# A change to a kernel

A Trainium2 kernel in raw Bass. Each change is traced through the code before it is run; then its result is given, and at the end why.

## The inputs

From the reference program:

~~~python
D_MODEL = 2048
BATCH = 1
SEQ = 256
DEPTH = 2
N_A_LAYERS = DEPTH // 2
N_B_LAYERS = DEPTH - N_A_LAYERS
SSM_WIDTH = D_MODEL // 2
SSM_GROUP = 16
SSM_GROUPS = SSM_WIDTH // SSM_GROUP
SSM_STATE = 64
DT_MIN = 0.001
DT_MAX = 0.1
N_HEADS = 16
HEAD_DIM = 128
N_KV_HEADS = 4
HEADS_PER_KV = N_HEADS // N_KV_HEADS
ATTN_WIDTH = N_HEADS * HEAD_DIM
KV_WIDTH = N_KV_HEADS * HEAD_DIM
N_BRANCH = 3
CMP_BLOCK = 32
CMP_STRIDE = 16
SEL_BLOCK = 64
N_SELECT = 16
WINDOW = 512
Q_BLOCK = 64
B_IN_WIDTH = ATTN_WIDTH * (1 + N_BRANCH) + N_BRANCH * N_HEADS
LN_EPS = 1e-5
DEEPNORM_ALPHA = (2 * DEPTH) ** 0.25
DEEPNORM_BETA = (8 * DEPTH) ** -0.25
MASK_VALUE = -1e30
FORCE_SCORE = 1e6
N_RET_HEADS = D_MODEL // (2 * HEAD_DIM)
N_NA_HEADS = D_MODEL // (2 * HEAD_DIM)
N_DIFF_HEADS = D_MODEL // (2 * HEAD_DIM)
N_X_HEADS = 4
X_HEAD_DIM = 128
N_MEM = 256
GRID_W = 64
NA_WIN_ROWS = 8
NA_WIN_COLS = 16
RET_CHUNK = 128
ATTN_BLOCK = 128
FFN_HIDDEN = -((-8 * D_MODEL) // (3 * 256)) * 256
def setup_inputs(seed=0):
    out = dict(first_inputs(seed))
    for name, value in second_inputs(seed + 1).items():
        if name != "x":
            out[name + "_2"] = value
    return out
def setup_inputs(seed=0):
    import zlib
    import numpy as np
    out = dict(_drawn_inputs(seed))
    spreads = {}
    factors = {'a_lam_re': 64.0,
     'a_lam_im': 48.056,
     'a_log_dt': 50.376,
     'a_b_re': 64.0,
     'a_b_im': 64.0,
     'a_c_re': 64.0,
     'a_c_im': 64.0,
     'a_b_glu': 8.0,
     'cmp_pos_k': 8.0,
     'cmp_pos_v': 8.0,
     'norm_xattn_g_2': 8.0,
     'norm_mem_g_2': 8.0,
     'norm_ffn_g_2': 2.766,
     'ret_out_g_2': 5.851,
     'na_q_g_2': 8.0,
     'na_k_g_2': 8.0,
     'na_rpb_2': 3.428,
     'diff_q_g_2': 7.781,
     'diff_k_g_2': 5.177,
     'lambda_k2_2': 3.317,
     'diff_out_g_2': 5.717,
     'xq_g_2': 8.0,
     'xk_g_2': 8.0}
    for name, (base, spread) in spreads.items():
        noise = np.random.default_rng([zlib.crc32(name.encode()), seed]).standard_normal(out[name].shape)
        drawn = base * np.exp(spread * noise) if base else spread * noise
        out[name] = jnp.asarray(drawn.astype(out[name].dtype))
    for name, factor in factors.items():
        out[name] = (out[name] * factor).astype(out[name].dtype)
    return out
~~~

## The kernel

This version passes the check below. Parts that the changes do not touch are left out, as marked.

~~~python
import math
from itertools import chain as join
from contextlib import ExitStack
import numpy as np
import concourse.bass as bass
from concourse import mybir
F32 = mybir.dt.float32
F32R = mybir.dt.float32r
ALU = mybir.AluOpType
ACT = mybir.ActivationFunctionType
AX_X = mybir.AxisListType.X
P = 128
D = 2048
T = 256
MT = T // P
# ... lines 16 to 24 left out
NH = 16
DH = 128
# ... lines 27 to 31 left out
H8 = 8
# ... lines 33 to 36 left out
XH = 4
# ... lines 38 to 40 left out
DEPTH = 2
ALPHA = (2 * DEPTH) ** 0.25
LN_EPS, RMS_EPS = 1e-5, 1e-6
SCALE = DH ** -0.5
# ... lines 45 to 61 left out
        self.eng, self.sem, self.n = eng, sem, 0
    def add(self, ins):
        ins.then_inc(self.sem, 1)
        self.n += 1
    def settle(self):
        self.eng.wait_ge(self.sem, self.n)
class Dense:
    def __init__(self, plan, src, kt, cols, blocks, chunks, style, iters=1, hidden=False, joined=False):
        self.src, self.kt, self.cols, self.blocks, self.style = src, kt, cols, blocks, style
# ... lines 71 to 93 left out
def program(nc, a, out):
    ctx = ExitStack()
    with ctx:
        def sb(name, *shape, dt=F32):
            return ctx.enter_context(nc.sbuf_tensor(name, list(shape), dt))
        def ps(name, *shape):
            return ctx.enter_context(nc.psum_tensor(name, list(shape), F32))
        def sem(name):
            return ctx.enter_context(nc.semaphore(name))
# ... lines 103 to 119 left out
        mem_kT = sb("mem_kT", P, DEPTH, XH, T)
        mem_v = sb("mem_v", P, DEPTH, MT, XH * DH)
        score = sb("score", P, 2, 512)
        probT = sb("probT", P, 2, 512)
        ident = sb("ident", P, P)
        flip = sb("flip", P, P)
        mean_of = sb("mean_of", P, P)
        causal = sb("causal", P, MT, T)
        earlier = sb("earlier", P, MT, T)
        later = causal
        time_row = earlier[:, 0, :]
# ... lines 131 to 138 left out
        colsA = sb("colsA", P, P)
# ... lines 140 to 143 left out
        lam = sb("lam", P, 8)
# ... lines 145 to 149 left out
        spare = sb("spare", P, KVH * DH)
        vcmp = spare[0:NCMP, :].rearrange("p (g d) -> p g d", g=KVH)
        rpb_pad = sb("rpb_pad", H8 * RPB_R, P)
        mark = sb("mark", P, 1)
        stats = sb("stats", P, MT, 24)
        moments = sb("moments", P, MT, 2)
        mean_sq = sb("mean_sq", P, MT)
# ... lines 157 to 162 stand in the diff
        rpb_dram = nc.dram_tensor("rpb_scratch", [H8 * RPB_R, P], F32, kind="Internal").ap()
        acc = ps("acc", P, 4, 512)
        psA = ps("psA", P, 2, 512)
        psB = ps("psB", P, 512)
        psC = ps("psC", P, 512)
        turn_banks = [psA[:, 0, :], psA[:, 1, :], psB[:, :], psC[:, :]]
        def area(at, *shape):
            n = int(np.prod(shape))
            v = arena[:, at:at + n]
            if len(shape) == 2:
                return v.rearrange("p (a b) -> p a b", a=shape[0])
            if len(shape) == 3:
                return v.rearrange("p (a b c) -> p a b c", a=shape[0], b=shape[1])
            return v
        hs = area(10752, MT, D)
        rowsA, rowsB, rowsC = area(8192, P), area(8320, P), area(8448, P)[0:64, :]
        uT, zT5, glT = (area(2048 * k, 8, T) for k in range(3))
        gT = uT
        s5_sin, s5_cos = ([area(4096 + 1024 * k + 512 * c, 2, T) for k in range(2)] for c in range(2))
        s5_work = [[area(6144 + 2048 * k + 512 * c, 2, T) for c in range(4)] for k in range(2)]
        b_raw, bbar_t = area(6144, 2, 512), area(7168, 512)
        turned_bc = [area(10240, 4, P), spare[:, :].rearrange("p (a b) -> p a b", a=4)]
        wide_bc = mem_v[:, 1].rearrange("p m d -> p (m d)")[:, 0:512].rearrange("p (a b) -> p a b", a=4)
        bbar = score
        c_raw = probT
        ln_rows = area(0, 2, D)
        kcT = area(0, KVH + 1, T)
        vcT = area(1280, KVH + 1, T)
        ksT = area(2560, KVH, T)
        kwT = area(3584, KVH, T)
        v_slc = area(4608, MT, 512)
        v_win = area(5632, MT, 512)
        qT = area(6656, NH // 2, T)
        zT = area(8704, NH // 2, T)
        gate_w = area(8704, FT, NGATE)
        oT = area(10752, NH, T)
        rqT, rkT, rgT = (area(2048 * k, H8, T) for k in range(3))
        rv = area(6144, MT, H8 * DH)
# ... lines 201 to 206 stand in the diff
        silu_g, hid_f, up_left = (ffn_tmp[:, k, :, :] for k in range(3))
        A_RE, A_IM, A_DT, A_D, A_BGLU = 0, 32, 64, 96, 104
        (C_RET, C_NAQ, C_NAK, C_DQ, C_DK, C_DO, C_XQ, C_XK, C_LAM) = (
# ... lines 210 to 234 left out
        sq_ready, mean_ready, hroot_ready, normed = (
            sem("squares_ready"), sem("head_mean_ready"), sem("head_root_ready"), sem("heads_normed"))
        diag_ready, spread_ready = sem("diagonals_ready"), sem("factors_spread")
        scores_ready, biased, max_ready, exp_ready = (
            sem("scores_ready"), sem("scores_biased"), sem("max_ready"), sem("exp_ready"))
# ... lines 240 to 245 stand in the diff
        phase_ready, trig_ready, bu_ready, bu_read = (
            sem("s5_phase_ready"), sem("s5_trig_ready"), sem("s5_bu_ready"), sem("s5_bu_read"))
# ... lines 248 to 281 left out
        kv_mem = [(feat(a["w_xkv_2"][l], 0, XH, joined=False), tok(a["w_xkv_2"][l], 1, 1, 4)) for l in range(DEPTH)]
# ... lines 283 to 290 left out
        for hh in range(2):
            b_q.append(feat(a["b_w_in"][0], 8 * hh, 8, 2))
            b_z.append([feat(a["b_w_in"][0], NH * (r + 1) + 8 * hh, 8, 2, joined=False) for r in range(BRANCHES)])
# ... lines 294 to 303 left out
        def tail(l):
            xq = feat(a["w_xq_2"][l], 0, XH)
# ... lines 306 to 317 left out
        c_q, c_k = feat(a["w_in_c_2"][0], 0, NH, 4), feat(a["w_in_c_2"][0], NH, NH, 4)
# ... lines 319 to 321 left out
        def attn(q, k, K, v, mode, bias=None, gate=None, first=True, last=True, halves=1, **more):
            return dict(q=q, k=k, K=K, v=v, mode=mode, bias=bias, gate=gate, first=first, last=last,
                        halves=halves, **more)
        nsa = []
        for hh in range(2):
            nsa.append([])
            for r in range(BRANCHES):
                part = []
                for h8 in range(NH // 2):
                    h = hh * (NH // 2) + h8
                    g = h // (NH // KVH)
                    gate = gates[:, :, r * NH + h:r * NH + h + 1].rearrange("p m o -> p (m o)")
                    if r == 0:
                        u = attn(qT[:, h8, :], kcmpT[:, g, :], NCMP, lambda t, o, g=g: vcmp[:, g, :], "bias",
                                 cmp_mask[:, :, :], gate)
                    else:
                        kk, vv = ((ksT, v_slc), (kwT, v_win))[r - 1]
                        u = attn(qT[:, h8, :], kk[:, g, :], T,
                                 lambda t, o, g=g, vv=vv: vv[:, t, g * DH:(g + 1) * DH], "bias",
                                 causal[:, :, :], gate, causal=True)
                    u.update(fin="gate", r=r, h=h, h8=h8, output_after=(b_z[hh][r], h8 // 2))
                    if hh == 1 and r == 0 and h8 == 0:
                        u.update(scores_after=b_q[1])
                    part.append(u)
# ... lines 346 to 359 stand in the diff
        groups = units = 0
        for part in (*nsa[0], *nsa[1], na, xat[0], dif, xat[1]):
            for u in part:
                u["n"], u["group"] = units, groups
# ... lines 364 to 383 stand in the diff
                  RMS_FFN[1]: 7}
        STATS_IN_DRAIN = [LN1, LN2, RMS_XA[0], RMS_FFN[0], RMS_MIX[1], RMS_XA[1], RMS_FFN[1]]
# ... lines 386 to 409 left out
        def take_left(act, ph, i, c, dst):
            act.wait_ge(blocks_done, ph.blocks_before(i, c, ph.blocks))
            first = 2 * ph.pair(c)
            act.copy(dst, acc[:, first:first + 2, 0:T]).then_inc(left_out, 1)
# ... lines 414 to 427 left out
        SPLITS = [(src, n, *into(H, L, first, n)) for src, n, H, L, first in (
            (gT, 8, geluH, geluL, 0), (glT, 8, actH, actL, 0), (oT, NH, actH, actL, 0), (rgT, H8, actH, actL, 0),
            (nqT, H8, actH, actL, H8), (xoT, XH, actH, actL, 0), (dqT, NH, actH, actL, 0),
            (xoT, XH, actH, actL, 0))]
# ... lines 432 to 434 left out
        rows = [
# ... lines 436 to 440 left out
            (rowsA[C_NAQ:C_NAQ + 1, :], a["na_q_g_2"]),
# ... lines 442 to 525 left out
        def _(pool):
# ... lines 527 to 645 left out
            pool.dma_start(gate_w, a["b_w_in"][0, :, NH * DH * (1 + BRANCHES):].rearrange(
# ... lines 647 to 654 left out
            chain.add(pool.iota(later[:, :, :], [[-P, MT], [1, T]], base=0, channel_multiplier=-1,
                                allow_small_or_imprecise_dtypes=True))
            chain.settle()
            chain.add(pool.tensor_scalar(earlier[:, :, :], later[:, :, :], -1.0, 0.0, ALU.mult, ALU.max))
            chain.settle()
            pool.tensor_scalar(later[:, :, :], later[:, :, :], 0.0, None, ALU.max).then_inc(lags_made, 1)
# ... lines 661 to 664 left out
            pool.wait_ge(ro_copied, H8)
            for r in range(ROWS):
                for h in range(H8):
                    src = bass.AP(tensor=rpb_dram.tensor,
                                  offset=(h * RPB_R + WIN_R - 1 - r) * P,
                                  ap=[[1, GRID], [P, ROWS], [1, GRID]])
# ... lines 671 to 676 stand in the diff
                for _ in turn_steps(call, src, rms):
                    pass
            def turn_steps(call, src, rms=None):
                for k in range(FT // 2):
                    if rms is not None and k % (FT // 4) == 0:
                        for m in range(MT):
                            pe.wait_ge(scaled[m], 2 * SCALED[rms] - 1 + k // (FT // 4))
# ... lines 684 to 696 left out
            def one_block(ph, i, c, b, turn_call=None, splits=(), hidden_before=None):
                xH, xL = (geluH, geluL) if ph is s5_glu else (hidH, hidL) if ph.hidden else (actH, actL)
# ... lines 699 to 704 left out
                if ph.style == "tok":
# ... lines 706 to 710 left out
                    for t in range(ph.kt):
                        k = b * ph.kt + t
                        for m in range(MT):
                            rows = slice(m * P, (m + 1) * P)
                            for n, (x, w) in enumerate(((xH, high), (xH, low), (xL, high))):
                                ins = pe.matmul(pair[:, m, :], x[:, k, rows], w[:, t, :],
                                                start=k == 0 and n == 0, stop=k == last_k and n == 2)
                elif ph.joined:
                    bank = pair[:, b, :]
                    for t in range(ph.kt):
                        if turn_call is not None and i == 0 and c == 0 and b == 0:
# ... lines 722 to 726 left out
                else:
                    for f in range(ph.cols // P):
                        dst = pair[:, 0, (b + f) * T:(b + f + 1) * T]
                        for t in range(ph.kt):
                            if turn_call is not None and i == 0 and c == 0 and b == 0:
# ... lines 732 to 748 left out
            def head_means(part):
                for t in range(len(part) + 2):
                    yield
                    if t < len(part):
# ... lines 753 to 755 left out
                        if n >= 2:
                            pe.wait_ge(hroot_ready, n - 1)
                        squares = [score[:, n % 2, j * P:(j + 1) * P] for j in range(2 * MT)]
                        if u["wide"]:
                            for m in range(MT):
                                for f in range(2):
                                    ins = pe.matmul(psA[:, n % 2, m:m + 1], squares[f * MT + m],
                                                    mean_of[:, 0:1], start=f == 0, stop=f == 1)
                        else:
                            for j in range(2 * MT):
# ... lines 766 to 779 stand in the diff
                    if t < len(part):
                        u = part[t]
# ... lines 782 to 784 left out
                        if n >= 2:
                            pe.wait_ge(biased, n - 1)
                        for m, at, K in spans(u):
                            ins = pe.matmul(psA[:, n % 2, at:at + K], u["q"][:, m * P:(m + 1) * P],
# ... lines 789 to 791 left out
                    if 0 <= t - 1 < len(part):
# ... lines 793 to 797 left out
                        for m, at, K in spans(u):
                            for kt in range(-(-K // P)):
                                w = min(P, K - kt * P)
                                to = kt * T + (0 if "causal" in u and kt == 1 else m * P)
                                ins = pe.transpose(psB[0:w, to:to + P],
                                                   score[:, n % 2, at + kt * P:at + kt * P + w], ident[:, :])
                        ins.then_inc(probs_turned, 1)
                    if 0 <= t - 2 < len(part):
# ... lines 806 to 813 left out
                        for o in range(u["halves"]):
                            for kt in range(kts):
                                w = min(P, K - kt * P)
                                first = P if "causal" in u and kt == 1 else 0
                                ins = pe.matmul(psC[:, o * T + first:(o + 1) * T], u["v"](kt, o),
                                                probT[0:w, n % 2, kt * T:(kt + 1) * T - first],
# ... lines 820 to 830 left out
            pe.transpose(psA[:, 0, 0:P], rowsA[:, :], ident[:, :])
            pe.transpose(psA[:, 1, 0:P], rowsB[:, :], ident[:, :])
            pe.transpose(psB[:, 0:64], rowsC[:, :], ident[0:64, 0:64]).then_inc(cols_turned, 1)
# ... lines 834 to 836 left out
            pe.matmul(psC[:, 0:2], mean_of[:, :], lam[:, 0:2], start=True, stop=True).then_inc(lam_sum, 1)
# ... lines 838 to 913 left out
            for m in range(MT):
                for k in range(FT):
                    for part, (x, w) in enumerate(((actH, gateH), (actH, gateL), (actL, gateH))):
                        ins = pe.matmul(psB[:, m * NGATE:(m + 1) * NGATE], x[:, k, m * P:(m + 1) * P], w[:, k, :],
# ... lines 918 to 920 left out
            pe.matmul(psC[:, 0:KVH * NCMP], w2[:, 0, :], cmp_hid[:, 0, :], start=True, stop=True)\
# ... lines 922 to 924 left out
            for g in range(KVH):
                ins = pe.matmul(psC[0:NCMP, g * DH:(g + 1) * DH], cmp_hid[:, 1, g * NCMP:(g + 1) * NCMP],
# ... lines 927 to 942 left out
            def retention():
                for t in range(H8 + 1):
                    if t < H8:
                        if t >= 2:
                            pe.wait_ge(rs_decayed, t - 1)
                        for m in range(MT):
                            ins = pe.matmul(psA[:, t % 2, m * T:(m + 1) * T], rkT[:, t, m * P:(m + 1) * P],
# ... lines 950 to 952 left out
                    if t >= 1:
# ... lines 954 to 957 left out
                        for m in range(MT):
                            ins = pe.matmul(psC[:, 0:T], rv[:, m, h * DH:(h + 1) * DH],
                                            score[:, h % 2, m * T:(m + 1) * T], start=m == 0, stop=m == MT - 1)
                        ins.then_inc(ro_ready, 1)
            def turn_biases():
                for h in range(H8):
# ... lines 964 to 966 left out
                    pe.matmul(psA[:, h % 2, :], flip[:, :], table[:, h, :], start=True, stop=True)\
                        .then_inc(bias_turned, 1)
# ... lines 969 to 975 stand in the diff
            await_chunks(pe, ab_nv)
            alternate(attend(na), block_steps(ab_rg), [1] * 8)
            dense(ab_out, splits=[S_RET, S_NA])
            def tail_pe(l):
                xq, xo, parts = layers[l]
# ... lines 981 to 987 stand in the diff
                turn(TURN_FFN[l], hs, RMS_FFN[l])
                for k, (ffn_in, ffn_out) in enumerate(parts):
                    dense(ffn_in, TURN_FFN[l] if k == 0 else None)
                    dense(ffn_out, hidden_before=(l * FFN_T + sum(FFN_PARTS[:k])) // 2)
            tail_pe(0)
            turn(TURN_MIX[1], hs, RMS_MIX[1])
# ... lines 994 to 1000 stand in the diff
            tail_pe(1)
        @block.scalar
        def _(act):
            chain = Chain(act, act_step)
            def root_of_mean_square(call, eps):
                act.wait_ge(ms_ready, call + 1)
                act.activation(root[:, :], mean_sq[:, :], ACT.Sqrt, bias=consts[:, eps:eps + 1])\
                    .then_inc(root_ready, 1)
            def rms_rows(call, src):
                root_of_mean_square(call, 0)
                act.wait_ge(rstd_ready, call + 1)
                for k in range(2):
                    cols = slice(k * D // 2, (k + 1) * D // 2)
                    act.activation(hs[:, 1, cols], src[:, 1, cols], ACT.Identity, scale=rstd[:, 1:2])\
# ... lines 1015 to 1018 left out
            def turn_steps(call, gain=None):
                for n in range(8 * call, 8 * call + 8):
                    act.wait_ge(turned, n + 1)
                    for f in range(2):
                        bank = turn_bank(n)[:, f * T:(f + 1) * T]
                        k = 2 * (n - 8 * call) + f
                        scale = 1.0 if gain is None else colsB[:, gain + k:gain + k + 1]
                        act.activation(actH[:, k, :], bank, ACT.Identity, scale=scale).then_inc(turned_h, 1)
                    if n % 2 == 1:
                        yield
            def split(which, ready=None):
                src, n, high, _ = SPLITS[which]
                for k in range(0, n, 4):
                    if ready is not None:
# ... lines 1033 to 1035 left out
            def split_weights(slot, split_slot, number, landings, first):
# ... lines 1037 to 1039 left out
                for k in range(2):
                    cols = slice(k * HALF, (k + 1) * HALF)
                    act.copy(wH[:, split_slot, cols], ring[:, slot, cols]).then_inc(h_made, 1)
            def split_at(n):
                split_weights(n % SLOTS, n % SPLIT_SLOTS, n, 16 * (n // SLOTS + 1), n)
            def one_block(ph, i, c, b, fn):
# ... lines 1046 to 1051 left out
                elif b == ph.blocks - 1 and fn is not None:
# ... lines 1053 to 1064 left out
            def head_roots(part):
                for t in range(len(part) + 2):
# ... lines 1067 to 1075 left out
                    if 0 <= t - 1 < len(part):
                        u = part[t - 1]
# ... lines 1078 to 1086 stand in the diff
            def attend(part):
                for t in range(len(part) + 3):
                    if t < len(part):
                        u = part[t]
                        n = u["n"]
                        act.wait_ge(max_ready, n + 1)
# ... lines 1093 to 1099 stand in the diff
                        u = part[t - 1]
                        n, K = u["n"], u["K"]
# ... lines 1102 to 1106 left out
                        act.copy(probT[0:w, n % 2, 0:size], psB[0:w, 0:size]).then_inc(probT_ready, 1)
# ... lines 1108 to 1110 left out
            def small_numbers():
                act.wait_ge(cols_turned, 1)
                act.copy(colsA[:, :], psA[:, 0, 0:P]).then_inc(cols_copied, 1)
                act.copy(colsB[:, :], psA[:, 1, 0:P]).then_inc(cols_copied, 1)
                act.copy(colsC[:, :], psB[:, 0:64]).then_inc(cols_copied, 1)
                yield
                act.wait_ge(lam_sum, 1)
                act.activation(lam[:, 2:4], psC[:, 0:2], ACT.Exp, scale=float(P)).then_inc(lam_exp, 1)
                act.wait_ge(lg_abs, 1)
                chain.add(act.activation(decay[:, 2, :], decay[:, 2, :], ACT.Exp, scale=-1.0))
                chain.settle()
                act.activation(decay[:, 2, :], decay[:, 2, :], ACT.Ln, bias=consts[:, 3:4]).then_inc(lg_ln, 1)
                chain.add(act.activation(ssm[:, 0, :], colsA[:, A_DT:A_DT + 32], ACT.Exp))
# ... lines 1124 to 1129 left out
                act.activation(ssm[:, 4, :], ssm[:, 3, :], ACT.Sin, scale=TURN).then_inc(s5_trig0, 1)
                chain.add(act.activation(ssm[:, 5, :], ssm[:, 3, :], ACT.Abs))
                chain.settle()
                act.activation(ssm[:, 5, :], ssm[:, 5, :], ACT.Sin, scale=-TURN, bias=consts[:, 2:3])\
# ... lines 1134 to 1142 left out
            def s5_trig(q):
                sin, cos = s5_sin[q % 2], s5_cos[q % 2]
                act.wait_ge(phase_ready, q + 1)
                act.activation(sin, cos, ACT.Sin, scale=TURN).then_inc(trig_ready, 1)
                chain.add(act.activation(cos, cos, ACT.Abs))
                chain.settle()
                act.activation(cos, cos, ACT.Sin, scale=-TURN, bias=consts[:, 2:3]).then_inc(trig_ready, 1)
            def s5_turned(i):
                act.wait_ge(z_turned, i + 1)
                act.copy(turned_bc[i % 2], psB[:, :].rearrange("p (a b) -> p a b", a=4)).then_inc(z_copied, 1)
# ... lines 1153 to 1186 left out
            def glu_gate(i, c, src):
                for f in range(2):
                    ft = 2 * c + f
                    ins = act.activation(glT[:, ft, :], src[:, f, :], ACT.Sigmoid,
                                         bias=colsA[:, A_BGLU + ft:A_BGLU + ft + 1])
# ... lines 1192 to 1203 left out
            act.copy(mark[:, :], consts[:, 0:1]).then_inc(h_made, 2 * len(W1_BLOCKS))
            split_at(W1_BLOCKS.stop)
            for s in range(2):
                act.wait_ge(cmp_bias_ready, s + 1)
                act.activation(cmp_hid[:, s, :], psA[:, s, 0:KVH * NCMP], ACT.Gelu_apprx_tanh,
                               bias=cmp_bias[:, s:s + 1]).then_inc(cmp_hid_ready, 1)
            act.wait_ge(gate_w_landed, 16)
            act.copy(gateH[:, :, :], gate_w).then_inc(gate_h, 1)
# ... lines 1212 to 1219 left out
            def silu_z(k):
                def fn(i, c, src):
                    tile = 4 * i + 2 * c
                    if k > 0:
# ... lines 1224 to 1226 left out
                        else:
                            act.wait_ge(branch_summed, NH * hh + 8 * (r - 1) + tile + 2)
# ... lines 1229 to 1233 left out
            act.wait_ge(branch_summed, 2 * NH)
# ... lines 1235 to 1239 left out
            def decays():
                for h in range(H8):
                    yield
                    act.wait_ge(decay_arg, h + 1)
                    act.activation(table[:, h, :], table[:, h, :], ACT.Exp).then_inc(decay_ready, 1)
# ... lines 1245 to 1247 left out
            blocks = join(block_steps(ab_nq, nqT), block_steps(ab_nk, nkT), block_steps(ab_nv))
            for _ in range(8):
                next(blocks)
            act.wait_ge(ro_copied, H8)
            alternate(head_roots(norm_ret + norm_na), blocks, [1] * 12)
# ... lines 1253 to 1261 left out
            def tail_act(l):
# ... lines 1263 to 1265 left out
                dense(xq, xqT)
                await_chunks(act, xq)
                alternate(head_roots(norm_x[l]))
# ... lines 1269 to 1302 left out
            dense(c_q, dqT)
            blocks = join(block_steps(c_k, dkT), block_steps(c_v))
            alternate(head_roots(norm_c), blocks, [2] * 8 + [1] * 4)
# ... lines 1306 to 1312 stand in the diff
        @block.vector
        def _(dve):
# ... lines 1315 to 1376 left out
            def turn_steps(call, gain=None):
                for n in range(8 * call, 8 * call + 8):
                    dve.wait_ge(turned_h, 2 * n + 2)
                    for f in range(2):
                        bank = turn_bank(n)[:, f * T:(f + 1) * T]
                        k = 2 * (n - 8 * call) + f
                        scale = 1.0 if gain is None else colsB[:, gain + k:gain + k + 1]
                        dve.scalar_tensor_tensor(out=actL[:, k, :], in0=bank, scalar=scale,
# ... lines 1385 to 1400 left out
            def one_block(ph, i, c, b, fn, then=None):
# ... lines 1402 to 1407 left out
                elif b == ph.blocks - 1 and fn is not None:
                    drain_chunk(dve, ph, i, c, fn)
                    if then is not None:
# ... lines 1411 to 1421 left out
                            yield
            def head_norm(part):
# ... lines 1424 to 1447 stand in the diff
                                out=x[:, o, :], in0=x[:, o, :], scalar=colsA[:, u["g"][o]:u["g"][o] + 1],
                                in1=r[:, 0:T], op0=ALU.mult, op1=ALU.mult))
                        chain.settle()
                        dve.tensor_scalar(x, x, 1.0 - LAM_INIT, None, ALU.mult).then_inc(normed, 1)
                    else:
                        x = x.rearrange("p a t -> p (a t)")
                        dve.scalar_tensor_tensor(out=x, in0=x, scalar=colsA[:, u["g"][0]:u["g"][0] + 1],
                                                 in1=r[:, :], op0=ALU.mult, op1=ALU.mult).then_inc(normed, 1)
                    yield
            def attend(part):
                for t in range(len(part) + 3):
                    if 0 <= t - 1 < len(part):
# ... lines 1460 to 1462 left out
                        f = factor[:, n % 2, :]
# ... lines 1464 to 1468 left out
                        if u["gate"] is not None:
                            chain.add(dve.tensor_tensor(f, f, u["gate"], ALU.mult))
# ... lines 1471 to 1475 left out
                        else:
                            ins = dve.tensor_tensor(s, s, f.unsqueeze(2).to_broadcast([P, MT, K]), ALU.mult)
                        ins.then_inc(probs_ready, 1)
                    if t < len(part):
                        u = part[t]
                        n, K = u["n"], u["K"]
                        src = psA[:, n % 2, :].rearrange("p (m k) -> p m k", m=MT)[:, :, 0:K]
# ... lines 1483 to 1485 left out
                            dve.wait_ge(probs_turned, n - 1)
                        if "causal" in u:
# ... lines 1488 to 1501 stand in the diff
                            for m, at, K in spans(u):
                                ins = dve.tensor_reduce(neg_max[:, n % 2, m:m + 1], score[:, n % 2, at:at + K], AX_X,
# ... lines 1504 to 1514 stand in the diff
                        u = part[t - 3]
                        dve.wait_ge(o_ready, u["n"] + 1)
                        if u["fin"] == "gate":
                            await_chunk(dve, *u["output_after"])
                            dst = oT[:, u["h"], :] if u["r"] == 0 else zT[:, u["h8"], :]
                            ins = dve.tensor_tensor(dst, psC[:, 0:T], zT[:, u["h8"], :], ALU.mult)
                        elif u["halves"] == 2:
                            ins = dve.tensor_copy(u["to"], psC[:, :].rearrange("p (o t) -> p o t", o=2))
                        else:
                            ins = dve.tensor_copy(u["to"], psC[:, 0:T])
                        ins.then_inc(o_used, 1)
            def residual(ph, factor_, statistics=True):
                def add(i, c, src):
                    x = xtok[:, :, bass.ts(i * ph.body + c, ph.cols)]
                    if factor_ == 1.0:
                        return dve.tensor_tensor(x, x, src, ALU.add)
                    return dve.scalar_tensor_tensor(out=x, in0=x, scalar=factor_, in1=src, op0=ALU.mult,
                                                    op1=ALU.add)
# ... lines 1533 to 1557 left out
            dve.tensor_copy(rowsA[64:96, :].rearrange("j (h p) -> j h p", h=2),
                            ldt2[64:96, :].unsqueeze(2).to_broadcast([32, 2, STATES])).then_inc(s5_dt, 1)
# ... lines 1560 to 1563 left out
                chain.add(dve.tensor_scalar(ssm[:, out_, :], x, s1, s2, op0, op1))
                chain.settle()
            def V(k):
# ... lines 1567 to 1572 stand in the diff
                dve.tensor_tensor(lam[:, 1:2], colsA[:, C_LAM + 2:C_LAM + 3], colsA[:, C_LAM + 3:C_LAM + 4],
                                  ALU.mult).then_inc(lam_prod, 1)
                yield
                dve.wait_ge(lam_exp, 1)
                chain.add(dve.tensor_tensor(lam[:, 4:5], lam[:, 3:4], lam[:, 2:3], ALU.subtract))
                chain.settle()
                chain.add(dve.tensor_scalar(lam[:, 7:8], lam[:, 4:5], -LAM_INIT, None, ALU.add))
# ... lines 1580 to 1588 left out
                re, im = colsA[:, A_RE:A_RE + 32], colsA[:, A_IM:A_IM + 32]
# ... lines 1590 to 1631 left out
            def s5_bbar():
                def per_state(v):
                    return v.unsqueeze(2).to_broadcast([P, 32, GROUP])
                def wide(v):
# ... lines 1636 to 1746 left out
            dve.wait_ge(branch_summed, 2 * NH)
# ... lines 1748 to 1766 left out
            def retention():
                for t in range(H8 + 1):
# ... lines 1769 to 1777 left out
                    if t >= 1:
                        dve.wait_ge(ro_ready, t)
                        dve.tensor_copy(rqT[:, t - 1, :], psC[:, 0:T]).then_inc(ro_copied, 1)
            def mask_biases():
                for h in range(H8):
                    yield
                    dve.wait_ge(bias_turned, h + 1)
                    dve.tensor_tensor(table[:, h, :].rearrange("p (n c) -> p n c", c=GRID),
                                      psA[:, h % 2, :].rearrange("p (n c) -> p n c", c=GRID),
                                      col_mask[:, :].unsqueeze(1).to_broadcast([P, MT * ROWS, GRID]), ALU.add)\
                        .then_inc(bias_masked, 1)
            blocks = join(keep_steps(ab_nq, nqT), keep_steps(ab_nk, nkT), keep_steps(ab_nv, nv))
            alternate(retention(), blocks, [1] * 8)
            dve.wait_ge(ro_copied, H8)
            alternate(head_norm(norm_ret + norm_na), blocks, [1] * 12)
            alternate(mask_biases(), blocks, [1] * 4)
            dve.wait_ge(bias_masked, H8)
# ... lines 1795 to 1802 left out
            def tail_dve(l):
# ... lines 1804 to 1806 left out
                keep(xq, xqT)
                await_chunks(dve, xq)
                alternate(head_norm(norm_x[l]))
# ... lines 1810 to 1816 left out
                for ffn_in, ffn_out in parts:
# ... lines 1818 to 1842 left out
                    pairs_done += ffn_in.iters
                    residual(ffn_out, 1.0, statistics=ffn_out is parts[-1][1] and l == 0)
# ... lines 1845 to 1859 stand in the diff
N_CONST = 27
_IN = ['x', 'a_w_in', 'a_lam_re', 'a_lam_im', 'a_log_dt', 'a_b_re', 'a_b_im', 'a_c_re', 'a_c_im', 'a_d',
# ... lines 1862 to 1881 left out
~~~

## The check

Each version is built for the chip and then run in the instruction-level simulator with its race detector on. The run must end, and the outputs must be finite and agree with the reference within bounds. A version can fail by a data race, a semaphore race, a deadlock, NaN or inf, wrong values, a read of memory that it has not written, or a refusal by the build. The simulator fills memory that was never written with NaN and refuses most reads of bytes that still belong to an earlier tile.

## Change 1, to the kernel above

~~~diff
--- before.py
+++ after.py
@@ -157,6 +157,7 @@
         root = sb("root", P, MT)
         rstd = sb("rstd", P, MT)
         head_rms = sb("head_rms", P, 2, 4)
+        q_factor = sb("q_factor", P, MT * NH)
         neg_max = sb("neg_max", P, 2, MT)
         denom = sb("denom", P, 2, MT)
         factor = sb("factor", P, 2, MT)
@@ -201,6 +202,7 @@
         nqT, nkT, nv = area(12288, H8, T), rkT, rv
         table = area(8192, H8, 2 * T)
         dqT, dkT = area(0, NH, T), area(4096, NH, T)
+        alibi = [area(12288 + 512 * k, MT, T) for k in range(2)]
         dv = area(8192, MT, D)
         xqT = area(0, XH, T)
         xoT = area(1024, XH, T)
@@ -240,6 +242,7 @@
         probs_ready, probs_turned, probT_ready, o_ready, o_used = (
             sem("probs_ready"), sem("probs_turned"), sem("probT_ready"), sem("o_ready"), sem("o_used"))
         branch_summed = sem("branch_summed")
+        lags_summed, alibi_ready = sem("lags_summed"), sem("alibi_ready")
         s5_dt, s5_exp, s5_frac0, s5_trig0 = sem("s5_dt"), sem("s5_theta"), sem("s5_frac0"), sem("s5_trig0")
         bbar_ready, c_signed = sem("s5_bbar_ready"), sem("s5_c_signed")
         z_written, z_turned, z_copied = sem("s5_z_written"), sem("s5_z_turned"), sem("s5_z_copied")
@@ -346,14 +349,14 @@
                 nsa[hh].append(part)
         nsa_units = [u for half in nsa for part in half for u in part]
         na = [attn(nqT[:, h, :], nkT[:, h, :], T, lambda t, o, h=h: nv[:, t, h * DH:(h + 1) * DH], "bias",
-                   table[:, h, :].rearrange("p (q k) -> p q k", q=MT), fin="copy", to=nqT[:, h, :])
+                   table[:, h, :].rearrange("p (q k) -> p q k", q=MT), fin="copy", to=nqT[:, h, :], q_head=h)
               for h in range(H8)]
         xat = [[attn(xqT[:, h, :], mem_kT[:, l, h, :], T,
                      lambda t, o, h=h, l=l: mem_v[:, l, t, h * DH:(h + 1) * DH], "plain",
-                     fin="copy", to=xoT[:, h, :]) for h in range(XH)] for l in range(DEPTH)]
+                     fin="copy", to=xoT[:, h, :], q_head=h) for h in range(XH)] for l in range(DEPTH)]
         dif = [attn(dqT[:, 2 * h + c, :], dkT[:, 2 * h + c, :], T,
-                    lambda t, o, h=h: dv[:, t, h * T + o * DH:h * T + (o + 1) * DH], "alibi",
-                    bias=2.0 ** (-8.0 * (h + 1) / H8), gate=lam[:, 7:8].to_broadcast([P, MT]) if c else None,
+                    lambda t, o, h=h: dv[:, t, h * T + o * DH:h * T + (o + 1) * DH], "bias",
+                    bias=alibi[h % 2], q_head=2 * h + c, alibi_head=h, gate=lam[:, 7:8].to_broadcast([P, MT]) if c else None,
                     first=c == 0, last=c == 1, halves=2, fin="copy", to=dqT[:, 2 * h:2 * h + 2, :],
                     values_after=(c_v, h // 2))
                for h in range(H8) for c in range(2)]
@@ -364,20 +367,24 @@
                 units += 1
                 groups += u["last"]
         def pairs(v, n, g):
-            return [dict(x=v[:, k:k + 2, :], g=[g, g], wide=False) for k in range(0, n, 2)]
+            return [dict(x=v[:, k:k + 2, :], g=[g, g], wide=False, rows=False) for k in range(0, n, 2)]
+        def q_pairs(v, n):
+            return [dict(x=v[:, k:k + 2, :], wide=False, rows=True, factor=q_factor[:, MT * k:MT * (k + 2)])
+                    for k in range(0, n, 2)]
         norm_mem = [u for l in range(DEPTH) for u in pairs(mem_kT[:, l], XH, C_XK + l)]
         norm_ret = pairs(rqT, H8, C_RET)
-        norm_na = pairs(nqT, H8, C_NAQ) + pairs(nkT, H8, C_NAK)
-        norm_x = [pairs(xqT, XH, C_XQ + l) for l in range(DEPTH)]
-        norm_c = pairs(dqT, NH, C_DQ) + pairs(dkT, NH, C_DK)
+        norm_na = q_pairs(nqT, H8) + pairs(nkT, H8, C_NAK)
+        norm_x = [q_pairs(xqT, XH) for l in range(DEPTH)]
+        norm_c = q_pairs(dqT, NH) + pairs(dkT, NH, C_DK)
         norm_na[0]["after"], norm_na[H8 // 2]["after"] = ab_nq, ab_nk
         norm_c[0]["after"], norm_c[NH // 2]["after"] = c_q, c_k
-        norm_do = [dict(x=dqT[:, k:k + 2, :], g=[C_DO, C_DO + 1], wide=True) for k in range(0, NH, 2)]
-        n = 0
+        norm_do = [dict(x=dqT[:, k:k + 2, :], g=[C_DO, C_DO + 1], wide=True, rows=False) for k in range(0, NH, 2)]
+        n = spreads = 0
         for part in (norm_mem, norm_ret, norm_na, norm_x[0], norm_c, norm_do, norm_x[1]):
             for u in part:
-                u["n"] = n
+                u["n"], u["s"] = n, spreads
                 n += 1
+                spreads += not u["rows"]
         TURN_X, TURN_MEM, TURN_LN1, TURN_MIX, TURN_XA, TURN_FFN = 0, (1, 2), 3, (4, 7), (5, 8), (6, 9)
         RMS_MEM, LN1, LN2, RMS_MIX, RMS_XA, RMS_FFN = 0, 1, 2, (3, 6), (4, 7), (5, 8)
         SCALED = {RMS_MEM: 1, RMS_MIX[0]: 2, RMS_XA[0]: 3, RMS_FFN[0]: 4, RMS_MIX[1]: 5, RMS_XA[1]: 6,
@@ -671,6 +678,12 @@
                     q = r % 2
                     dst = table[GRID * q:GRID * (q + 1), h, (r // 2) * T:(r // 2 + 1) * T]
                     pool.dma_start(dst.rearrange("p (r c) -> p r c", c=GRID), src).then_inc(bias_landed, 16)
+            pool.wait_ge(lags_summed, 1)
+            for h in range(H8):
+                if h >= 2:
+                    pool.wait_ge(biased, dif[2 * (h - 2) + 1]["n"] + 1)
+                pool.tensor_scalar(alibi[h % 2], later[:, :, :], -2.0 ** (-8.0 * (h + 1) / H8), None, ALU.mult)\
+                    .then_inc(alibi_ready, 1)
         @block.tensor
         def _(pe):
             def turn(call, src, rms=None):
@@ -766,14 +779,14 @@
                                 ins = pe.matmul(psA[:, n % 2, j:j + 1], squares[j], mean_of[:, 0:1],
                                                 start=True, stop=True)
                         ins.then_inc(mean_ready, 1)
-                    if 0 <= t - 1 < len(part):
+                    if 0 <= t - 1 < len(part) and not part[t - 1]["rows"]:
                         u = part[t - 1]
-                        n = u["n"]
+                        k = u["s"]
                         w = T if u["wide"] else 2 * T
-                        pe.wait_ge(diag_ready, n + 1)
-                        if n >= 2:
-                            pe.wait_ge(normed, n - 1)
-                        pe.matmul((psB, psC)[n % 2][:, 0:w], mean_of[:, :], probT[:, n % 2, 0:w], start=True,
+                        pe.wait_ge(diag_ready, k + 1)
+                        if k >= 2:
+                            pe.wait_ge(normed, k - 1)
+                        pe.matmul((psB, psC)[k % 2][:, 0:w], mean_of[:, :], probT[:, k % 2, 0:w], start=True,
                                   stop=True).then_inc(spread_ready, 1)
             def attend(part):
                 for t in range(len(part) + 3):
@@ -969,7 +982,7 @@
             blocks = join(block_steps(ab_nq), block_steps(ab_nk), block_steps(ab_nv))
             alternate(retention(), blocks, [1] * 8)
             alternate(head_means(norm_ret + norm_na), blocks, [1] * 12)
-            pe.wait_ge(normed, norm_na[-1]["n"] + 1)
+            pe.wait_ge(normed, norm_na[-1]["s"] + 1)
             pe.wait_ge(bias_landed, 16 * ROWS * H8)
             alternate(turn_biases(), blocks, [1] * 4)
             pe.wait_ge(bias_masked, H8)
@@ -981,7 +994,6 @@
                 turn(TURN_XA[l], hs, RMS_XA[l])
                 dense(xq, TURN_XA[l])
                 alternate(head_means(norm_x[l]))
-                pe.wait_ge(normed, norm_x[l][-1]["n"] + 1)
                 alternate(attend(xat[l]))
                 pe.wait_ge(act_l, split_steps(S_X[l] + 1))
                 dense(xo)
@@ -994,7 +1006,7 @@
             dense(c_q, TURN_MIX[1])
             blocks = join(block_steps(c_k), block_steps(c_v))
             alternate(head_means(norm_c), blocks, [2] * 8 + [1] * 4)
-            pe.wait_ge(normed, norm_c[-1]["n"] + 1)
+            pe.wait_ge(normed, norm_c[-1]["s"] + 1)
             alternate(attend(dif), blocks, [1] * 12)
             alternate(head_means(norm_do))
             dense(c_out, splits=[S_DIF])
@@ -1078,9 +1090,13 @@
                         n = u["n"]
                         w = MT if u["wide"] else 2 * MT
                         act.wait_ge(mean_ready, n + 1)
-                        if n >= 2:
-                            act.wait_ge(diag_ready, n - 1)
-                        act.activation(head_rms[:, n % 2, 0:w], psA[:, n % 2, 0:w], ACT.Sqrt,
+                        if u["rows"]:
+                            rms = u["factor"]
+                        else:
+                            rms = head_rms[:, u["s"] % 2, 0:w]
+                            if u["s"] >= 2:
+                                act.wait_ge(diag_ready, u["s"] - 1)
+                        act.activation(rms, psA[:, n % 2, 0:w], ACT.Sqrt,
                                        bias=consts[:, 0:1], scale=0.5 if u["wide"] else 1.0)\
                             .then_inc(hroot_ready, 1)
                     yield
@@ -1093,7 +1109,6 @@
                         for m, at, K in spans(u):
                             s = score[:, n % 2, at:at + K]
                             act.activation(s, s, ACT.Exp, bias=neg_max[:, n % 2, m:m + 1],
-                                           scale=SCALE if u["mode"] == "alibi" else 1.0,
                                            accum_out=denom[:, n % 2, m:m + 1]).then_inc(exp_ready, 1)
                     yield
                     if 0 <= t - 1 < len(part):
@@ -1306,7 +1321,7 @@
             alternate(attend(dif), blocks, [1] * 12)
             act.wait_ge(o_used, dif[-1]["group"] + 1)
             alternate(head_roots(norm_do))
-            act.wait_ge(normed, norm_do[-1]["n"] + 1)
+            act.wait_ge(normed, norm_do[-1]["s"] + 1)
             split(S_DIF)
             dense(c_out)
             tail_act(1)
@@ -1424,24 +1439,24 @@
                 for t in range(len(part) + 2):
                     if 0 <= t - 1 < len(part):
                         u = part[t - 1]
-                        n = u["n"]
+                        k = u["s"]
                         w = MT if u["wide"] else 2 * MT
-                        r = head_rms[:, n % 2, 0:w]
-                        dve.wait_ge(hroot_ready, n + 1)
+                        r = u["factor"] if u["rows"] else head_rms[:, k % 2, 0:w]
+                        dve.wait_ge(hroot_ready, u["n"] + 1)
                         chain.add(dve.reciprocal(r, r))
                         chain.settle()
+                    if 0 <= t - 1 < len(part) and not part[t - 1]["rows"]:
                         dve.scalar_tensor_tensor(
-                            out=probT[:, n % 2, 0:w * P].rearrange("p (j t) -> p j t", t=P),
+                            out=probT[:, k % 2, 0:w * P].rearrange("p (j t) -> p j t", t=P),
                             in0=ident[:, :].unsqueeze(1).to_broadcast([P, w, P]), scalar=float(P),
                             in1=r.unsqueeze(2).to_broadcast([P, w, P]), op0=ALU.mult, op1=ALU.mult)\
                             .then_inc(diag_ready, 1)
-                    if t < 2:
+                    if t < 2 or part[t - 2]["rows"]:
                         yield
                         continue
                     u = part[t - 2]
-                    n = u["n"]
-                    x, r = u["x"], (psB, psC)[n % 2]
-                    dve.wait_ge(spread_ready, n + 1)
+                    x, r = u["x"], (psB, psC)[u["s"] % 2]
+                    dve.wait_ge(spread_ready, u["s"] + 1)
                     if u["wide"]:
                         for o in range(2):
                             chain.add(dve.scalar_tensor_tensor(
@@ -1488,14 +1503,19 @@
                             ins = dve.scalar_tensor_tensor(
                                 out=score[:, n % 2, P:2 * T], in0=psA[:, n % 2, P:2 * T], scalar=SCALE,
                                 in1=u["bias"].rearrange("p m k -> p (m k)")[:, P:2 * T], op0=ALU.mult, op1=ALU.add)
+                        elif "q_head" in u:
+                            if "alibi_head" in u:
+                                dve.wait_ge(alibi_ready, u["alibi_head"] + 1)
+                            for m in range(MT):
+                                r = q_factor[:, MT * u["q_head"] + m:MT * u["q_head"] + m + 1]
+                                if u["bias"] is None:
+                                    ins = dve.tensor_scalar(s[:, m, :], src[:, m, :], r, None, ALU.mult)
+                                else:
+                                    ins = dve.scalar_tensor_tensor(out=s[:, m, :], in0=src[:, m, :], scalar=r,
+                                                                   in1=u["bias"][:, m, :], op0=ALU.mult, op1=ALU.add)
                         elif u["mode"] == "bias":
                             ins = dve.scalar_tensor_tensor(out=s, in0=src, scalar=SCALE, in1=u["bias"],
                                                            op0=ALU.mult, op1=ALU.add)
-                        elif u["mode"] == "alibi":
-                            ins = dve.scalar_tensor_tensor(out=s, in0=later[:, :, :], scalar=-u["bias"] / SCALE,
-                                                           in1=src, op0=ALU.mult, op1=ALU.add)
-                        else:
-                            ins = dve.tensor_scalar(s, src, SCALE, None, ALU.mult)
                         ins.then_inc(biased, 1)
                         dve.wait_ge(biased, n + 1)
                         if "causal" in u:
@@ -1504,11 +1524,6 @@
                                                         ALU.max, negate=True)
                         else:
                             ins = dve.tensor_reduce(neg_max[:, n % 2, :], s, AX_X, ALU.max, negate=True)
-                        if u["mode"] == "alibi":
-                            chain.add(ins)
-                            chain.settle()
-                            ins = dve.tensor_scalar(neg_max[:, n % 2, :], neg_max[:, n % 2, :], SCALE, None,
-                                                    ALU.mult)
                         ins.then_inc(max_ready, 1)
                     yield
                     if 0 <= t - 3 < len(part) and part[t - 3]["last"]:
@@ -1567,6 +1582,10 @@
                 return ssm[:, k, :]
             def small_numbers():
                 dve.wait_ge(cols_copied, 3)
+                for k_gain, q_gain, n in ((C_NAK, C_NAQ, 1), (C_DK, C_DQ, 1), (C_XK, C_XQ, 2)):
+                    chain.add(dve.scalar_tensor_tensor(
+                        out=colsA[:, k_gain:k_gain + n], in0=colsA[:, k_gain:k_gain + n], scalar=SCALE,
+                        in1=colsA[:, q_gain:q_gain + n], op0=ALU.mult, op1=ALU.mult))
                 chain.add(dve.tensor_tensor(lam[:, 0:1], colsA[:, C_LAM:C_LAM + 1], colsA[:, C_LAM + 1:C_LAM + 2],
                                             ALU.mult))
                 chain.settle()
@@ -1845,15 +1864,14 @@
             tail_dve(0)
             rms_rows(RMS_MIX[1], xtok)
             turn_out(TURN_MIX[1], G_MIX + 16)
-            chain.add(dve.tensor_tensor(later[:, :, :], later[:, :, :], earlier[:, :, :], ALU.add))
-            chain.settle()
+            dve.tensor_tensor(later[:, :, :], later[:, :, :], earlier[:, :, :], ALU.add).then_inc(lags_summed, 1)
             keep(c_q, dqT)
             blocks = join(keep_steps(c_k, dkT), keep_steps(c_v, dv))
             alternate(head_norm(norm_c), blocks, [2] * 8 + [1] * 4)
             alternate(attend(dif), blocks, [1] * 12)
             dve.wait_ge(o_used, dif[-1]["group"] + 1)
             alternate(head_norm(norm_do))
-            dve.wait_ge(normed, norm_do[-1]["n"] + 1)
+            dve.wait_ge(normed, norm_do[-1]["s"] + 1)
             split(S_DIF)
             residual(c_out, 1.0)
             tail_dve(1)
~~~

### Trace

**Step 1. Hunks in order.**
- New SBUF `q_factor` [128, 32]. It adds 128 bytes per partition.
- `alibi`: two arena views at 12288 and 12800, each 512 columns.
- Semaphores `lags_summed` and `alibi_ready`.
- `na`, `xat` and `dif` units gain `q_head`. `dif` switches to mode "bias" with `alibi_head`.
- `q_pairs` makes units with `rows=True`. A second counter `s` counts only units that are not rows.
- Pool builds eight `alibi` tiles from `later`.
- PE `head_means`: the spread runs only for non-row units and uses `s`. Two `normed` waits move to `s`, and the one in `tail_pe` is deleted.
- ACT `head_roots`: row units write `q_factor`. `attend` loses its Exp scale.
- DVE `head_norm`: row units stop after the reciprocal. `attend` applies `q_factor`. The alibi rescale of `neg_max` goes.
- `small_numbers`: three gain products go into `colsA`.
- The lag sum increments `lags_summed`. Three other `normed` waits use `s`.

**Step 2. Is the algebra kept?** The mean matmul puts one value per query token in column `j = f*MT + m` of `psA[:, n % 2, 0:4]`. The root goes to `q_factor[:, MT*k:MT*(k+2)]`, so head k+f, half m lands at `MT*(k+f)+m`. The reader uses `MT * u["q_head"] + m`. For head 0 these are columns 0 and 1, for head 5 columns 10 and 11, and for head 15 columns 30 and 31. The score matmul has `u["q"][:, m*P:...]` stationary, so its output partition is also the query token. The q gain and SCALE move to the key gain. For `dif`, `-slope*|lag|` is added unscaled and Exp then needs no scale, which equals the old expression. Values agree.

**Step 3. Gains.** The three `scalar_tensor_tensor` instructions write the C_NAK, C_DK and C_XK columns after `cols_copied` reaches 3. The `chain.settle()` after the first `lam` product waits for all of them. They touch distinct columns, and each is elementwise in place. The key norms run on the same engine, and `C_XK` with width 2 covers both layers. Whether `norm_mem` is issued after `small_numbers` lies in lines not printed.

**Step 4. Numbers n and s.** `norm_mem` has four units (n 0–3, s 0–3) and `norm_ret` four (n 4–7, s 4–7). `norm_na` has four row units (n 8–11) and four key units (n 12–15, s 8–11). `norm_x[0]` has two row units, n = 16 and 17. `norm_c` has eight row units, n 18–25, then eight key units, n 26–33, s 12–19. `norm_do` takes s 20–27.

Increments of `diag_ready`, `spread_ready` and `normed` happen once per s. PE waits for `normed, k - 1` before bank k % 2 of psB/psC is rewritten. For s = 8 that is `normed >= 7`, so unit 6 is finished. DVE rewrites `probT[:, k % 2]` only after its earlier norm of s = k-2, which waited for `spread_ready`. No cycle appears across the row gap: row units never wait for a spread, and their roots wait only for `mean_ready`.

**Step 5. Operand `alibi`.** Arena 12288–13312 lies above `dv`, which ends at 8192 + 4096 = 12288. It lies inside `hs` (10752–14848). Are readers of `hs` done? Pool waits for `lags_summed`, which DVE increments after `turn_out(TURN_MIX[1], ...)`. That loop waits for `turned_h` up to its last block, and ACT reached that only after `turned`, so PE has finished reading `hs`. The wait closes the overlap.

For h = 2, Pool waits for `biased` past `dif[1]`, the last reader of `alibi[0]`. For h = 7 it waits for `dif[11]`. DVE waits for `alibi_ready, h + 1`. Pool touches only SBUF. The DVE instruction has one PSUM tensor input, one SBUF tensor and a [P, 1] SBUF scalar, within the one-PSUM-input limit of the Trainium skill's PSUM page.

**Step 6. `q_factor` across phases.** ACT writes, DVE inverts in place after `hroot_ready, u["n"] + 1`, and `chain.settle()` precedes any read. Before `norm_x[0]` overwrites columns 0–7, ACT's `attend(na)` has waited for `max_ready` of each unit. DVE increments that after `dve.wait_ge(biased, n + 1)`, so the reads have completed. The same holds from `xat[0]` to `norm_c`. No overwrite is early.

**Step 7. What did the deleted wait in `tail_pe` hold?** `pe.wait_ge(normed, norm_x[l][-1]["n"] + 1)` stood between `alternate(head_means(norm_x[l]))` and `alternate(attend(xat[l]))`. It said that q was normalised. It also implied more: `normed` follows `diag_ready`, which follows `hroot_ready`, so ACT's Sqrt had read `psA`.

For q itself the loss is harmless: q is no longer rewritten, and its squares preceded the means. For `psA`, follow layer 0:
- n = 16: PE waits `hroot_ready >= 15` and writes means into `psA[:, 0, 0:4]`.
- n = 17: PE waits `hroot_ready >= 16` and writes `psA[:, 1, 0:4]`. Sixteen increments cover units 0–15 only.
- t = 2 and 3: the row test skips the spread branch, so no wait is issued.

Attention units are 48 for `nsa` (0–47), then 8 for `na` (48–55), so `xat[0]` is 56–59. Unit 56 waits `biased >= 55`, met once `na` unit 54 was biased, long past. PE then writes `psA[:, 0, at:at + K]` from column 0. ACT's read of `psA[:, 0, 0:4]` for n = 16, which should give increment 17 of `hroot_ready`, has not been waited for by PE. Unit 57 (`biased >= 56`) needs unit 55 only, so it meets bank 1 and n = 17 the same way.

**Step 8. Does anything else order them?** `scores_after` is set only on an NSA unit. ACT waits for `mean_ready, n + 1` before the read, which orders the mean write before the read but not the read before the next write. DVE's biasing follows scores, so it cannot hold PE back. The key phases are safe: after `norm_na` and `norm_c`, PE waits for `normed` of later key units, and ACT's in-order roots cover the row units. `norm_x` has row units only, so nothing replaces the wait. Lines 782–784 and the body of `alternate` are left out; every printed wait leaves the pair open.

The PSUM page of the Trainium skill says a TensorE write and a ScalarE read on one bank × quadrant at once collide without arbitration, even at different columns. Here the bytes also coincide.

**Step 9. Remaining places.** After `norm_do`, all units are wide with s counted, and its waits hold. The layer 1 tail repeats the fault. The PE matmul for unit 56 comes directly behind the mean of n = 17, while ACT must still pass its semaphore wait, so an overlap is likely; a missing order is certain on the printed lines, whatever the schedule.

**Step 10. Forecast.** The values and the semaphore counts appear sound, and `alibi` is guarded. The first fault to be met should be the unordered PE score write into `psA` against ACT's Sqrt read in the first `tail_pe`, reported as a data race. Wrong cross-attention factors would rank behind it.

Verdict before the run: it fails with a data race (chance of passing: 8 in 100).

### Result

The version failed with a data race.

~~~text
PsumBankConflict: PSUM bank conflict (core 0): Activation READ(psA) and the earlier PE WRITE(psA) both use PSUM bank 4, partitions 0-31, and nothing orders them: the earlier instruction is PE instruction #9015 and engine Activation is only synchronized with PE instructions through #9009.
Prior Instruction I-11590 :  PE Matmult out=[dt.float32@psA_set+256:[[1024, 128], [1, 256]]] in=[dt.float32@mem_kT_set:[[2048, 128], [1, 256]], dt.float32@arena_set+128:[[14848, 128], [1, 128]]] start_tensor_calc=True stop_tensor_calc=True tile_size=(128, 128) tile_position=(0, 0)  update:S[scores_ready]++1
Current Instruction I-24581 : ACT Activation wait:S[head_mean_ready]>=17 out=[dt.float32@q_factor_set:[[32, 128], [1, 4]]] in=[dt.float32@psA_set:[[1024, 128], [1, 4]], dt.float32@consts_set:[[5, 128], [1, 1]], 1, 0] func=ActivationFunctionType.Sqrt  update:S[head_root_ready]++1
~~~

## Trying a fix

Step 7 found it: ACT's Sqrt reads `psA` columns 0-3 after `head_mean_ready` 17, unit 16, while PE #9015 writes scores and is ordered only through #9009. A repair must make PE wait for both layers' `hroot_ready`; `normed` no longer counts these units.

~~~diff
--- before.py
+++ after.py
@@ -995,4 +995,5 @@
                 dense(xq, TURN_XA[l])
                 alternate(head_means(norm_x[l]))
+                pe.wait_ge(hroot_ready, norm_x[l][-1]["n"] + 1)
                 alternate(attend(xat[l]))
                 pe.wait_ge(act_l, split_steps(S_X[l] + 1))
~~~

Each Sqrt increments `hroot_ready` once per unit, so counts 18 in layer 0 and the last unit's n + 1 in layer 1 cover both `psA` banks. ACT's roots depend only on means already issued by PE, so no cycle arises. ACT also awaited the `xq` chunks, which likely orders `xqT`. No space is added. The remaining risk is a hidden fault in the later `alibi` or gain code, whose left-out neighbours cannot be checked. Chance of passing: 85 in 100.

The patched version passed the check.

The run confirms that PE's wait behind ACT's roots removes the conflict, and the check finds no second fault; it was not run on a chip. This cures the fault and keeps the change. Unit 56 gives up its overlap with the root of n = 17, and both layers are mended.

In the cause, "PE #9015 writes scores and is ordered only through #9009" reverses the message: Activation is synchronized with PE only through #9009. "Must" is too strong: a wait on a DVE signal after the reciprocals would also do. The `xqT` remark guesses at left-out lines and says "likely".

## Why change 1 failed

The deciding rule is in the message and the PSUM page: two engines on one bank and quadrant must be ordered, even at different columns.

In the starting kernel two waits held PE until ACT had read the means: the spread's `diag_ready` wait, which row units now skip, and the `normed` wait that the change deleted. Either was enough, because `normed` follows `diag_ready`, which follows `hroot_ready`.

A chip could be harmed: for accesses at the same time the page gives PSUM_COLLISION and wrong reads, and the m = 0 matmul writes columns 0–3 over the means (not run).

The trace in hindsight. The forecast was right, and step 7 decided it.

Step 7 is false in "t = 2 and 3: the row test skips the spread branch": with two units that test acts at t = 1 and 2; at t = 3 the range test fails. Step 9 is false in "After `norm_do`, all units are wide": `norm_x[1]` follows it and has only row units; the wide ones are those of `norm_do` itself.

The result settles the doubt about left-out lines 782–784 and `alternate`: nothing there orders the pair. Step 3 left open when `norm_mem` is issued; the patched version keeps that code and passed. The second fault that step 10 ranked behind the race, wrong cross-attention factors, does not show in the patched version.

To carry over. When a wait is removed because its data is no longer rewritten, list every other access it also waited for, such as another engine's read of a PSUM bank that the next matmul reuses, and find the remaining order that covers each.
